# A change to a kernel

A Trainium2 kernel in Tile. Each change is traced through the code before it is run; then its result is given, and at the end why.

## The inputs

From the reference program:

~~~python
D_MODEL = 1024
BATCH = 1
SEQ = 256
DEPTH = 1
N_META = 16
CHUNK = 128
Q_BLOCK = 128
PAD = CHUNK - N_META
D_SSD = 2 * D_MODEL
SSD_HEAD_DIM = 64
H_SSD = D_SSD // SSD_HEAD_DIM
SSD_GROUPS = 4
D_STATE = 128
CONV_K = 4
CONV_DIM = D_SSD + 2 * SSD_GROUPS * D_STATE
H_ATT = 16
ATT_HEAD_DIM = 64
D_ATT = H_ATT * ATT_HEAD_DIM
N_COLS = D_SSD + CONV_DIM + H_SSD + D_ATT + 3 * D_ATT + H_ATT + 2 * D_MODEL
EPS = 1e-6
DEPTH_2 = 2
CONV_CH = 512
N_HEADS = 8
HEAD_DIM = 64
ATTN_CH = N_HEADS * HEAD_DIM
D_MIX = CONV_CH + ATTN_CH
D_IN = 2 * CONV_CH + 3 * ATTN_CH
CONV_K_2 = 31
GRID_W = 64
WIN_R = 8
WIN_C = 16
Q_CB = 16
N_CB = GRID_W // Q_CB
BAND_C = Q_CB + WIN_C
D_FF = 2816
N_EXPERTS = 8
TOP_K = 2
D_FF_EXPERT = 3584
MOE_BLK = 128
N_DENSE = (DEPTH_2 + 1) // 2
N_MOE = DEPTH_2 // 2
D_PLE = 256
LN_EPS = 1e-5
DEEPNORM_ALPHA = (2.0 * DEPTH_2) ** 0.25
DEEPNORM_BETA = (8.0 * DEPTH_2) ** -0.25
_drawn_inputs = setup_inputs
def setup_inputs(seed=0):
    out = dict(first_inputs(seed))
    for name, value in second_inputs(seed + 1).items():
        if name != "x":
            out[name + "_2"] = value
    return out
def setup_inputs(seed=0):
    import zlib
    import numpy as np
    out = dict(_drawn_inputs(seed))
    spreads = {}
    factors = {'b_in_2': 5.729,
     'conv_b_2': 5.953,
     'conv_ln_g_2': 7.331,
     'conv_ln_b_2': 14.11,
     'rpb_2': 64.0,
     'ple_gate_b_2': 25.535,
     'b_out_2': 3.403}
    for name, (base, spread) in spreads.items():
        noise = np.random.default_rng([zlib.crc32(name.encode()), seed]).standard_normal(out[name].shape)
        drawn = base * np.exp(spread * noise) if base else spread * noise
        out[name] = __import__('jax').numpy.asarray(drawn.astype(out[name].dtype))
    for name, factor in factors.items():
        out[name] = (out[name] * factor).astype(out[name].dtype)
    return out
~~~

## The kernel

This version passes the check below. Parts that the changes do not touch are left out, as marked.

~~~python
from contextlib import ExitStack
import numpy as np
import concourse.bass as bass
import concourse.tile as tile
from concourse import mybir
F32 = mybir.dt.float32
F32R = mybir.dt.float32r
BF16 = mybir.dt.bfloat16
I32 = mybir.dt.int32
AF = mybir.ActivationFunctionType
OP = mybir.AluOpType
AX = mybir.AxisListType
PSUM = bass.MemoryType.PSUM
P = 128
D = 1024
NT = 2
KD = 8
META = 16
TALL = META + NT * P
UNIT = 2048
# ... lines 21 to 30 left out
NE = 8
FE = 3584
NJ = FE // 512
def _kt(w):
    k, n = w.shape
# ... lines 36 to 38 left out
def _cols(w):
    return [_flat(_kt(w[:, c:c + 256])) for c in range(0, w.shape[1], 256)]
def _rows(w, width):
    n = UNIT // width
    out = []
    for c in range(0, w.shape[1], width):
        t = _kt(w[:, c:c + width])
        out += [_flat(t[:, k:k + n]) for k in range(0, t.shape[1], n)]
# ... lines 47 to 87 left out
def _stream_moe(w1, w3, w2):
    out = np.empty((NE, 6 * NJ, P, UNIT), np.float32)
    for e in range(NE):
        for j in range(NJ):
# ... lines 92 to 95 left out
def _consts():
    i = np.arange(P)
    ident = np.eye(P)
# ... lines 99 to 105 left out
    return np.concatenate([ident, tri, stri, caus, sgn, iota, less], 1).astype(np.float32)
_, C_TRI, C_STRI, C_CAUS, C_SGN, C_IOTA, C_LESS = 0, 128, 256, 384, 512, 513, 641
# ... lines 108 to 116 left out
def _per_part(v):
    return np.ascontiguousarray(v.reshape(-1, P).T)
def _host(i):
    g = {k: np.asarray(v) for k, v in i.items()}
    a = {}
    w_in = g["w_in"][0]
    a["x"] = g["x"].reshape(NT, P, D)
    a["meta"] = g["meta_tokens"]
    a["ws"] = np.stack(_stream1(w_in, g["w_proj_ssd"][0], g["w_proj_att"][0], g["w_out"][0]))
    a["wdf"] = _flat(_kt(np.concatenate([w_in[:, O_DT:O_DT + 32], w_in[:, O_F:O_F + 16]], 1)))
    a["consts"] = _consts()
    cw = g["conv_w"][0]
    bdf = np.zeros((P, 1), np.float32)
    bdf[:32, 0] = g["dt_bias"][0]
    bdf[32:48, 0] = g["fgate_bias"][0]
    a["cols1"] = np.concatenate(
        [bdf, _per_part(g["conv_b"][0])] + [_per_part(cw[t]) for t in range(4)]
        + [_per_part(g["gate_bias"][0])], 1)
    a["rows1"] = np.concatenate([g["norm_pre"][0], g["ssd_norm"][0], g["norm_post"][0],
                                 g["a_log"][0], g["d_skip"][0]])[None]
    a["ws2"], a["cols2"], a["rows2"], a["rpb"], a["pT"] = [], [], [], [], []
    dr, dc = _rpb_index()
    for l in range(2):
        a["ws2"] += _stream_mix(g["w_in_2"][l], g["w_out_2"][l], g["ple_w_2"][l], g["ple_gate_w_2"][l])
        if l == 0:
            a["ws2"] += _stream_ffn(g["ffn_w1_2"][0], g["ffn_w3_2"][0], g["ffn_w2_2"][0])
        a["cols2"].append(np.concatenate(
            [_per_part(g["b_in_2"][l])] + [_per_part(g["conv_w_2"][l][t]) for t in range(31)]
            + [_per_part(g[n][l]) for n in ("conv_b_2", "conv_ln_g_2", "conv_ln_b_2")], 1))
        a["rows2"].append(np.stack([g[n][l] for n in ("b_out_2", "ln1_g_2", "ln1_b_2", "ple_gate_b_2",
                                                     "ln2_g_2", "ln2_b_2")]))
        t = np.pad(g["rpb_2"][l], ((0, 0), (0, 0), (0, 1)), constant_values=NEG)[:, dr, dc].reshape(4, 2, NT, P, NT * P)
        a["rpb"].append(t.transpose(0, 3, 1, 2, 4).reshape(4, P, 1024))
        a["pT"].append(_kt(np.ascontiguousarray(g["p_2"][l, 0].T)))
    a["ws2"], a["cols2"], a["rows2"], a["rpb"], a["pT"] = (
        np.stack(a[n]) for n in ("ws2", "cols2", "rows2", "rpb", "pT"))
    a["rows_in"] = np.stack([g["ln_in_g_2"], g["ln_in_b_2"]])
    a["wm"] = _stream_moe(g["moe_w1_2"][0], g["moe_w3_2"][0], g["moe_w2_2"][0])
    a["wr"] = np.concatenate([_flat(_kt(g["w_router_2"][0])), _per_part(g["ln2_g_2"][1]), _per_part(g["ln2_b_2"][1])], 1)
    return a
R_PRE, R_SSD, R_POST, R_AL = 0, 1024, 3072, 4096
def _steps(order):
    return [(e, order[:i].count(e)) for i, e in enumerate(order)]
def _moe_order(steps):
# ... lines 161 to 170 stand in the diff
WHOLE = [a + i for a in (0, 52) for i in (1, 2, 3, 4, 15, 16)]
FIXED = [e for e, _ in _moe_order(STEPS)].index(4)
class Unit:
    def __init__(self, raw, parts, width):
        self.raw = raw.rearrange("p (k c) -> p k c", c=width)
        self.parts = [[t.rearrange("p (k c) -> p k c", c=width) for t in p] for p in parts]
        self.n = UNIT // width
    def __call__(self, k, c=slice(None)):
        i, k = divmod(k, self.n // len(self.parts))
        return [t[:, k, c] for t in self.parts[i]]
class Kern:
    def __init__(self, tc, ctx, A, nring=(4, 3)):
        self.tc, self.nc, self.A, self.ctx = tc, tc.nc, A, ctx
        nc = self.nc
        self.dram = ctx.enter_context(tc.tile_pool(name="dram", bufs=1, space=bass.MemoryType.DRAM))
        self.const = ctx.enter_context(tc.tile_pool(name="const", bufs=1))
        self.rawp = ctx.enter_context(tc.tile_pool(name="rawp", bufs=nring[0]))
        self.splp = ctx.enter_context(tc.tile_pool(name="splp", bufs=HALVES * nring[1]))
        self.small = ctx.enter_context(tc.tile_pool(name="small", bufs=2))
        self.ps = ctx.enter_context(tc.tile_pool(name="ps", bufs=1, space=PSUM))
        self.hold = ctx.enter_context(ExitStack())
        self.x1 = self.hold.enter_context(tc.tile_pool(name="hold", bufs=1, side="right")).tile([P, NT, D], F32, name="ha")
        self.raws, self.spls = [self.rawp] * nring[0], [self.splp] * (HALVES * nring[1])
        self.ahead, self.ready = 2, []
        self.srcs = [(A["ws"][i],) for i in range(A["ws"].shape[0])]
        self.srcs += [(A["ws2"][i], i not in WHOLE) for i in range(A["ws2"].shape[0])]
        if "wm" in A:
            self.srcs += [(A["wm"][0, u], e in WIDE) for e, u in _moe_order(STEPS)[:FIXED]]
    def load_ident(self):
        self.cst = self.const.tile([P, N_CONST], F32, name="cst")
        self.nc.scalar.dma_start(self.cst[:, :P], self.A["consts"][:, :P])
        self.ident = self.cst[:, :P]
    def load_consts(self):
        nc, c = self.nc, self.cst
        nc.sync.dma_start(c[:, P:], self.A["consts"][:, P:])
        self.tri = c[:, C_TRI:C_TRI + P]
        self.stri = c[:, C_STRI:C_STRI + P]
        self.sgn = c[:, C_SGN:C_SGN + 1]
        self.ones = self.const.tile([P, P], F32, name="ones")
        nc.gpsimd.memset(self.ones, 1.0)
        self.identb = self.const.tile([P, P], BF16, name="identb")
        nc.vector.tensor_copy(self.identb, self.ident)
        self.nidentb = self.const.tile([P, P], BF16, name="nidentb")
        nc.vector.tensor_scalar(self.nidentb, self.ident, -1.0, None, op0=OP.mult)
# ... lines 215 to 218 left out
    def bank(self, shape, name):
        return self.ps.tile(shape, F32, name=name, bufs=2 if name == "tp" else 3)
    def prepare(self, src, split=True):
        nc = self.nc
        raw = self.next_of(self.raws).tile([P, UNIT], F32, name="raw")
        nc.sync.dma_start(raw, src)
        out, w = [], UNIT // HALVES
        for i in range(HALVES if split else 0):
# ... lines 227 to 229 left out
            x = raw[:, w * i:w * i + w]
            nc.scalar.copy(hi, x)
            nc.vector.tensor_sub(lo, x, hi.bitcast(F32))
            out.append((hi, lo))
        return raw, out
    def next_of(self, pools):
        pools.append(pools.pop(0))
        return pools[-1]
    def rows_unit(self, width):
        while self.srcs and len(self.ready) <= self.ahead:
            self.ready.append(self.prepare(*self.srcs.pop(0)))
        return Unit(*self.ready.pop(0), width)
    def cols_unit(self):
        return self.rows_unit(256)
# ... lines 244 to 248 left out
    def f_out(self, out, w, c, x, t0, t1):
        n = w.n
        for k in range(n):
# ... lines 252 to 254 left out
            else:
                self.nc.tensor.matmul(out, w.raw[:, k, c:c + P], x[2][:, k, t0:t1], start=k == 0, stop=k == n - 1)
    def t_out(self, outs, w, k0, x, t0, kall):
        n = w.n
        for tb in range(NT):
            for k in range(n):
                kk = k0 + k
                s = slice(t0 + tb * P, t0 + (tb + 1) * P)
                self.mm3(outs[tb], x[0][:, kk, s], x[1][:, kk, s], *w(k),
                         kk == 0, kk == kall - 1)
    def t_jobs(self, jobs, x, t0=0):
        for tb in range(NT):
            s = slice(t0 + tb * P, t0 + (tb + 1) * P)
            for outs, w, ks in jobs:
                for k, kk, start, stop in ks:
                    if w.parts:
                        self.mm3(outs[tb], x[0][:, kk, s], x[1][:, kk, s], *w(k), start, stop)
                    else:
                        self.nc.tensor.matmul(outs[tb], x[2][:, kk, s], w.raw[:, k], start=start, stop=stop)
# ... lines 274 to 276 left out
    def rstd(self, v, n=P):
        nc = self.nc
        y, t, p = (self.small.tile([P, 2], F32, name="rs_" + c)[:n, :v.shape[1]] for c in "ytp")
        nc.vector.tensor_scalar(y.bitcast(I32), v.bitcast(I32), -0.5, 1597463007.0,
                                op0=OP.mult, op1=OP.add)
        def vyy():
            if v.shape[1] == 1:
# ... lines 284 to 295 left out
    def row(self, pool, src, off, n, name, bufs=None, eng=None):
# ... lines 297 to 300 left out
    def all_rows(self, src, r0, n, c0, width):
        w = src.shape[1]
# ... lines 303 to 310 left out
    def first_block(self):
        tc, nc, A = self.tc, self.nc, self.A
        with ExitStack() as ctx:
            ph = ctx.enter_context(tc.tile_pool(name="b1", bufs=1))
            u = (ph.tile([P, KD, TALL], F32R, name="uhi"), ph.tile([P, KD, TALL], F32R, name="ulo"))
            self.cols1 = ph.tile([P, 137], F32, name="cols1")
            with tc.tile_pool(name="dts", bufs=1, side="right") as rp:
                wdf = rp.tile([P, KD * 48], F32, name="wdf")
# ... lines 319 to 323 left out
            with tc.tile_pool(name="ssd", bufs=1, side="right") as sp:
                af = self.x1.rearrange("p a b -> p (a b)").rearrange("p (k t) -> p k t", t=NT * P)
                with tc.tile_pool(name="att", bufs=1) as ap:
# ... lines 327 to 333 left out
                p1 = yp.tile([P, KD, NT * P], F32, name="p1")
# ... lines 335 to 347 left out
            with tc.tile_pool(name="mrg", bufs=1, side="right") as mp:
# ... lines 349 to 356 left out
    def b1_norm(self, u, others):
        tc, nc, A = self.tc, self.nc, self.A
        with tc.tile_pool(name="nrm", bufs=1, side="right") as pool:
            xs = []
            self.load_ident()
            xm = pool.tile([META, D], F32, name="xm")
            for tb in range(NT):
                x = pool.tile([P, D], F32, name=f"x{tb}")
                nc.sync.dma_start(x, A["x"][tb])
                xs.append((x, P, META + tb * P))
                if tb == 0:
                    g = self.row(pool, A["rows1"], R_PRE, D, "gpre", eng=nc.sync)
                    nc.sync.dma_start(xm, A["meta"])
                    xs.append((xm, META, 0))
            others()
            self.load_consts()
            for x, n, c0 in xs:
# ... lines 374 to 376 left out
                for h in range(2):
                    tp = self.bank([P, 4, P], "tp")
                    for k in range(4):
                        nc.tensor.transpose(tp[:, k, :n], xn[:, (4 * h + k) * P:(4 * h + k + 1) * P],
                                            self.ident[:n, :n])
                    self.split(u[0][:, 4 * h:4 * h + 4, c0:c0 + n], u[1][:, 4 * h:4 * h + 4, c0:c0 + n],
                               tp[:, :, :n])
    def b1_dt(self, sc, rp, u, raw, al):
# ... lines 385 to 391 left out
        with tc.tile_pool(name="dt", bufs=1, side="right") as pool:
            hi = pool.tile([P, KD, N], F32R, name="wdfh")
            lo = pool.tile([P, KD, N], F32R, name="wdfl")
            self.split(hi, lo, raw.rearrange("p (k c) -> p k c", c=N))
            acc = self.bank([P, TALL], "acc")[:N]
            for k in range(KD):
                self.mm3(acc, hi[:, k], lo[:, k], u[0][:, k], u[1][:, k], k == 0, k == KD - 1)
# ... lines 399 to 418 left out
            for c, (a, b) in enumerate(cks):
                nc.tensor.transpose(tp[:b - a, c, :], x[:, a:b], self.ident[:N, :N])
# ... lines 421 to 425 left out
        sm = self.bank([P, 8, 32], "sm")
# ... lines 427 to 472 left out
        for src, dst, n, ck in ((nckn, self.rnck, 16, cks),
                                (acs[:, 1:], self.racs, 32, ((0, P), (P, 2 * P)))):
            tp = self.bank([P, TALL], "tp")
            for c, (a, b) in enumerate(ck):
                nc.tensor.transpose(tp[:n, a:b], src[:b - a, c], self.ident[:b - a, :b - a])
# ... lines 478 to 480 left out
    def conv_tile(self, sp, ps, m, out):
        nc, c = self.nc, self.cols1
        w = [c[:, 25 + 24 * t + m:26 + 24 * t + m] for t in range(4)]
        acc = sp.tile([P, TALL], F32, name="cacc", bufs=2)
        nc.scalar.activation(acc, ps, AF.Identity, bias=c[:, 1 + m:2 + m], scale=w[3])
        for d in (1, 2, 3):
            nc.vector.scalar_tensor_tensor(acc[:, d:], ps[:, :TALL - d], w[3 - d], acc[:, d:],
                                           op0=OP.mult, op1=OP.add)
        th = sp.tile([P, TALL], F32, name="cth", bufs=1)
        nc.scalar.activation(th, acc, AF.Tanh, scale=0.5)
        nc.vector.scalar_tensor_tensor(out, th, 1.0, acc, op0=OP.add, op1=OP.mult)
    def b1_xbc(self, sp, g, u):
# ... lines 493 to 501 left out
        tp = self.bank([P, 4, P], "tp")
        nc.tensor.transpose(tp[:META, 0, :], bc[:, 0, :META], self.ident)
        nc.tensor.transpose(tp[:, 1, :], bc[:, 0, META:META + P], self.ident)
# ... lines 505 to 507 left out
        for j in range(4):
# ... lines 509 to 514 left out
            xf.append(x)
        xt = sp.tile([P, 3, 512], F32, name="xt", bufs=2)
        for c, (a, b) in enumerate(cks):
            n = b - a
            tp = self.bank([P, 4, P], "tp")
            for j in range(4):
                nc.tensor.transpose(tp[:n, j, :], xf[j][:, a:b], self.ident)
            nc.scalar.copy(xt[:n, c], tp[:n].rearrange("p a b -> p (a b)"))
        return bc, bt, xt
    def b1_z(self, sp, g, u):
        nc = self.nc
        zw = sp.tile([P, NT, 512], F32, name="zw", bufs=2)
        zp = [self.bank([P, 512], "acc") for _ in range(NT)]
        for k0 in (0, 4):
            w = self.rows_unit(512)
            self.t_out(zp, w, k0, u, META, KD)
# ... lines 531 to 534 left out
    def b1_ssd(self, sp, g, parts, zw, y):
# ... lines 536 to 539 left out
        hs = slice(8 * g, 8 * g + 8)
        def hb(t, n=P):
            return t[:n, hs][:, :, None].to_broadcast([n, 8, 64])
# ... lines 543 to 556 left out
        for c in (1, 2):
# ... lines 558 to 585 left out
            for j in range(4):
                nc.tensor.transpose(tp[:, j], yt[:, j * P:(j + 1) * P], self.ident)
            tt = slice((c - 1) * P, c * P)
            self.split(y[0][:, 4 * g:4 * g + 4, tt], y[1][:, 4 * g:4 * g + 4, tt], tp)
    def b1_qkv(self, ap, g, u):
# ... lines 591 to 599 left out
        for dst, t0 in ((q, META), (k, 0), (v, 0)):
            w = self.cols_unit()
            for j in range(2):
                acc = self.bank([P, TALL], "acc")[:, t0:]
                self.f_out(acc, w, j * P, u, t0, TALL)
                if dst is q:
                    for e in range(2):
                        r = slice(64 * e, 64 * e + 64)
                        nc.scalar.activation(q[r, j, e], acc[r], AF.Copy, scale=-0.125)
                else:
                    nc.scalar.copy(dst[:, j], acc)
        for c, (s0, s1) in enumerate(cks):
            n = s1 - s0
            tp = self.bank([P, 2, P], "tp")
            for j in range(2):
                nc.tensor.transpose(tp[:n, j, :], v[:, j, s0:s1], self.ident)
# ... lines 616 to 623 left out
    def b1_att(self, ap, g, q, k, vt, z, a):
        nc = self.nc
        last = None
        for hd in range(5):
            if hd < 4:
                new = self.b1_logits(ap, g, hd, q, k)
            if last:
# ... lines 631 to 636 left out
                for tb, L in enumerate(last):
                    nc.tensor.transpose(tpm[:, tb], L[:, :META], self.ident)
                    nc.tensor.transpose(tpx[:, tb], L[:, META:META + P], self.ident)
                    if tb:
                        nc.tensor.transpose(tpx[:, 2], L[:, META + P:], self.ident)
# ... lines 642 to 652 left out
    def b1_logits(self, ap, g, hd, q, k):
# ... lines 654 to 660 left out
        for tb in range(NT):
# ... lines 662 to 673 left out
            out.append(L)
        return out
    def b1_merge(self, mp, yp, u, y, af, p1):
# ... lines 677 to 680 left out
        mhi = mp.tile([P, KD, T], F32R, name="mhi")
        mlo = mp.tile([P, KD, T], F32R, name="mlo")
        for m in range(KD):
            w = self.rows_unit(P)
# ... lines 685 to 688 left out
        for j in range(4):
# ... lines 690 to 692 left out
            for e in range(2):
# ... lines 694 to 698 left out
                nc.scalar.activation(mhi[:, m], t, AF.Copy, scale=0.5)
                nc.vector.scalar_tensor_tensor(mlo[:, m], t, 0.5, mhi[:, m].bitcast(F32),
                                               op0=OP.mult, op1=OP.subtract)
        outs = [[self.ps.tile([P, 512], F32, name="sm" if c * tb else "acc", bufs=3) for tb in range(NT)]
# ... lines 703 to 709 left out
        for some in ([(0, 0)], [(0, 4), (1, 0), (1, 4)]):
            self.t_jobs([(outs[c], self.rows_unit(512), [(k, k0 + k, k0 + k == 0, k0 + k == KD - 1) for k in range(4)])
                         for c, k0 in some], (mhi, mlo))
        for tb in range(NT):
            for c in range(2):
                cc = slice(512 * c, 512 * c + 512)
                nc.scalar.activation(scr, outs[c][tb], AF.Square, accum_out=ss[:, tb, c:c + 1])
                nc.vector.tensor_mul(self.x1[:, tb, cc], outs[c][tb], gp[:, cc])
# ... lines 718 to 750 left out
    def to_f(self, h, tb, hT):
        for q in range(2):
            tp = self.bank([P, 4, P], "tp")
            for k in range(4):
                self.nc.tensor.transpose(tp[:, k], h[:, (4 * q + k) * P:(4 * q + k + 1) * P], self.ident)
# ... lines 756 to 760 left out
    def second_block(self, hT, out):
# ... lines 762 to 764 left out
        wr = keep.tile([P, KD * (NE + 2)], F32, name="wr")
        nc.scalar.dma_start(wr, self.A["wr"])
        self.gb = wr[:, KD * NE:]
        self.wr = tuple(keep.tile([P, KD, NE], F32R, name=n) for n in ("wrh", "wrl"))
        for l in range(2):
            if l:
                self.split(*self.wr, wr[:, :KD * NE].rearrange("p (k e) -> p k e", e=NE))
# ... lines 772 to 784 left out
    def ple_prod(self, l):
        phi, plo = self.p
        self.pw = self.hp.tile([P, NT, D], F32, name="pw")
        w = self.rows_unit(D)
# ... lines 789 to 798 left out
        else:
            self.pb = [self.row(self.hp, self.A["rows2"], (6 * l + 3) * D + 512 * c, 512, n)
                       for c, n in enumerate(("pT", "phi"))]
    def transposed(self):
        return tuple(self.hp.tile([P, KD, NT * P], F32 if n == "hh" else F32R, name=n) for n in ("hhi", "hlo", "hh"))
    def mix(self, l, h, hT, h1):
# ... lines 805 to 807 left out
        with ExitStack() as ctx:
            mp = ctx.enter_context(tc.tile_pool(name="mix", bufs=1, side="right"))
# ... lines 810 to 838 left out
            def logits(hd):
                Ls.append(self.nb_logits(mp, hd, q, k, A["rpb"][l]))
# ... lines 841 to 858 left out
            vp = [self.bank([P, 512], "acc") for _ in range(NT)]
            for k0 in (0, 4):
                w = self.rows_unit(512)
                self.t_out(vp, w, k0, hT, 0, KD)
            for tb in range(NT):
                nc.scalar.copy(v[:, tb], vp[tb])
            cat = (mp.tile([P, KD, T], F32R, name="cathi"), mp.tile([P, KD, T], F32R, name="catlo"))
# ... lines 866 to 869 left out
            for t in range(31):
                for m in range(4):
                    w = cl[:, 20 + m + 4 * t:21 + m + 4 * t]
                    if t == 0:
                        nc.scalar.activation(cv[:, m], u[:, m, 0:T], AF.Copy, scale=w)
# ... lines 875 to 883 left out
            for tb in range(NT):
                tp = self.bank([P, 4, P], "sm")
                for m in range(4):
                    nc.tensor.transpose(tp[:, m], cv[:, m, tb * P:tb * P + P], self.ident)
                self.layer_norm(tp.rearrange("p a b -> p (a b)"), cn[:, tb], None, None, n=512)
            for m in range(4):
                tp = self.bank([P, T], "sm")
                for tb in range(NT):
                    nc.tensor.transpose(tp[:, tb * P:tb * P + P], cn[:, tb, m * P:m * P + P], self.ident)
# ... lines 893 to 897 left out
                nc.scalar.activation(cat[0][:, m], s, AF.Copy, scale=0.5)
                nc.vector.scalar_tensor_tensor(cat[1][:, m], s, 0.5, cat[0][:, m].bitcast(F32),
                                               op0=OP.mult, op1=OP.subtract)
            outs = [[self.ps.tile([P, 512], F32, name="sm" if c * tb else "acc", bufs=3) for tb in range(NT)]
                    for c in range(2)]
            for k0 in (4, 0):
                self.t_jobs([(outs[c], self.rows_unit(512), [(k, k0 + k, k0 + k == 4, k0 + k == 3) for k in range(4)])
                             for c in range(2)], cat)
            nT = self.transposed()
            with tc.high_priority():
                for tb in range(NT):
                    for c in range(2):
                        cc = slice(512 * c, 512 * c + 512)
                        nc.vector.tensor_add(r[:, tb, cc], r[:, tb, cc], outs[c][tb])
# ... lines 912 to 914 left out
    def nb_logits(self, mp, hd, q, k, rpb):
# ... lines 916 to 922 left out
        for tb in range(NT):
# ... lines 924 to 933 left out
            nc.scalar.activation(L, L, AF.Copy, scale=sm)
            out.append(L)
        return out
    def nb_out(self, mp, hd, L, v, cl, cat):
# ... lines 938 to 943 left out
        tp = self.bank([P, 2, T], "tp")
        for tb in range(NT):
            for c in range(2):
                nc.tensor.transpose(tp[:, c, tb * P:tb * P + P], L[tb][:, c * P:c * P + P], self.ident)
# ... lines 948 to 956 left out
    def ple(self, h, hT, r, pb, pgs):
        nc, A = self.nc, self.A
        for c in range(2):
            outs = [self.bank([P, 512], "acc") for _ in range(NT)]
            self.t_jobs([(outs, self.rows_unit(512), [(k, k0 + k, k0 + k == 0, k0 + k == KD - 1) for k in range(4)])
                         for k0 in (0, 4)], hT)
            cc = slice(512 * c, 512 * c + 512)
            for tb in range(NT):
                t = pgs[:, tb]
                nc.vector.tensor_add(t, outs[tb], pb[c])
# ... lines 967 to 970 left out
    def dense(self, l, h, hT, h2):
        tc, nc, A = self.tc, self.nc, self.A
        T = NT * P
        with ExitStack() as ctx:
# ... lines 975 to 978 left out
            g2 = self.rowk(A["rows2"], (6 * l + 4) * D)
# ... lines 980 to 982 left out
            for j in range(FF // 256):
                w1 = self.cols_unit()
                w3 = self.cols_unit()
                for e in range(2):
# ... lines 987 to 990 left out
                    nc.scalar.activation(s, p1, AF.Silu)
# ... lines 992 to 995 left out
            outs = [[self.ps.tile([P, 512], F32, name="sm" if c * tb else "acc", bufs=3) for tb in range(NT)]
                    for c in range(2)]
            for i, n in ((0, 8), (8, 8), (16, 8), (24, 8), (32, 12)):
                jobs = []
                for j in range(i, i + n, 4):
                    w = self.rows_unit(512)
                    for q in range(4):
                        c, k = divmod(j + q, KF)
                        jobs.append((outs[c], w, [(q, k, k == 0, k == KF - 1)]))
                self.t_jobs(jobs, (ghi, glo))
            nT = self.transposed()
            with tc.high_priority():
                for tb in range(NT):
                    for c in range(2):
                        cc = slice(512 * c, 512 * c + 512)
                        nc.vector.tensor_add(r[:, tb, cc], r[:, tb, cc], outs[c][tb])
                    self.layer_norm(r[:, tb], h2[:, tb], g2, b2)
                    self.to_f(h2[:, tb], tb, nT)
            return nT
    def moe(self, l, h, hT, out):
        tc, nc, A = self.tc, self.nc, self.A
        mm = nc.tensor.matmul
        with ExitStack() as ctx:
            raw2 = ctx.enter_context(tc.tile_pool(name="raw2", bufs=3))
            mp = ctx.enter_context(tc.tile_pool(name="moe", bufs=1))
            self.gat = ctx.enter_context(tc.tile_pool(name="gat", bufs=1))
            self.xgs, self.xns, self.ohs = [], [self.gat] * 2, [self.gat] * 2
# ... lines 1023 to 1030 left out
            with tc.high_priority():
# ... lines 1032 to 1034 left out
                for k in range(KD):
                    self.mm3(lp, wrh[:, k], wrl[:, k], hT[0][:, k], hT[1][:, k], k == 0, k == KD - 1)
# ... lines 1037 to 1039 left out
                for tb in range(NT):
                    nc.tensor.transpose(lq[:, tb], lt[:, tb * P:tb * P + P], self.ident[:NE, :NE])
# ... lines 1042 to 1044 left out
                for tb in range(NT):
# ... lines 1046 to 1053 left out
                    nc.vector.tensor_reduce(sel[:, tb], gt, axis=AX.X, op=OP.add)
# ... lines 1055 to 1067 left out
                nc.vector.tensor_reduce(mx, lg, axis=AX.X, op=OP.max, negate=True)
# ... lines 1069 to 1071 left out
                nc.vector.tensor_reduce(gs, gate, axis=AX.X, op=OP.add)
# ... lines 1073 to 1087 left out
            nc.vector.tensor_reduce(rank, gt, axis=AX.X, op=OP.add)
# ... lines 1089 to 1091 left out
            def choose(dst, src, ind, n):
                nc.vector.tensor_mul(eq[:, :n], ind, src[:, None, :].to_broadcast([P, n, NE]))
                nc.vector.tensor_reduce(dst, eq[:, :n], axis=AX.X, op=OP.add)
# ... lines 1095 to 1106 left out
            nc.vector.tensor_reduce(whof[:, NE + MORE:], ovf, axis=AX.X, op=OP.add)
            order = rt.tile([P, NE + 1], F32, name="order")
            choose(order[:, :NE], ovf[:, :NE], self.less, NE)
            nc.vector.tensor_reduce(order[:, NE:], ovf[:, :NE], axis=AX.X, op=OP.add)
# ... lines 1111 to 1113 left out
            def overflowing(dst, src):
                some = rt.tile([P, NE + 1], F32, name="some", bufs=2)
# ... lines 1116 to 1121 left out
                nc.vector.tensor_reduce(dst[0], each, axis=AX.X, op=OP.add)
# ... lines 1123 to 1125 left out
            posp = mp.tile([P, NT, NE + 1 + MORE], F32, name="posp")
            gatep = mp.tile([P, NT, NE + 1 + MORE], F32, name="gatep")
            for tb in range(NT):
                choose(posp[:, tb, :NE], pos[:, tb], perm, NE)
                choose(gatep[:, tb, :NE], gate[:, tb], perm, NE)
                overflowing((posp[:, tb, NE + 1:], caps), posp[:, tb, :NE])
                overflowing((gatep[:, tb, NE + 1:], None), gatep[:, tb, :NE])
            nc.vector.tensor_scalar(posp[:, :, NE:NE + 1], posp[:, :, 1:2], -128.0, None, op0=OP.add)
            nc.vector.tensor_copy(gatep[:, :, NE:NE + 1], gatep[:, :, 1:2])
            r = h
            self.ple(h, hT, r, self.pb, self.x1[:, :, :512])
            self.t = thi, tlo
            first = self.gather(gate, first, oh)
            rctx2.close()
            self.hctx.close()
            self.hold.close()
            raw4 = ctx.enter_context(tc.tile_pool(name="raw4", bufs=1, side="right"))
            self.raws = [raw4] + self.raws
            self.ahead = 3
            self.mp = ctx.enter_context(tc.tile_pool(name="exp", bufs=1, side="right"))
            self.xgs, self.xns, self.ohs = [], [self.gat] * 2, [self.gat] * 2
            def narrow():
                self.raws = [p for p in self.raws if p is not raw3]
            def widen():
                rctx.close()
                more = ctx.enter_context(tc.tile_pool(name="more", bufs=1, side="right"))
                self.xgs = [more] * 4
                self.xns = [more] * 3 + self.xns
                self.ohs = [more] * 4 + self.ohs
                self.ya = more
            es = [nc.sync.value_load(who[0:1, i:i + 1], min_val=0, max_val=NE - 1) for i in range(1, NE)]
            self.srcs += [(A["wm"][0, u] if e == 0 else self.wsrc(es[e - 1], u), e in WIDE)
                          for e, u in _moe_order(STEPS)[FIXED:]]
            a, b, q = P, P // 2, P // 4
            fin, stats, gb = [], [], []
            def rows():
                for i in range(2):
                    t = self.ya.tile([P, D], F32, name=f"y{5 + i}")
                    for c in range(2):
                        acc = self.bank([P, 4, P], "acc")
                        for k in range(4):
                            at = KD * i + 4 * c + k
                            mm(acc[:, k], self.gb[:, at:at + 1].to_broadcast([P, P]), self.ident, start=True, stop=True)
                        nc.scalar.copy(t[:, 512 * c:512 * c + 512], acc.rearrange("p a b -> p (a b)"))
                    gb.append(t)
                fin.extend(self.ya.tile([P, D], F32, name=n) for n in ("y7", "y8"))
                stats.append(self.mp.tile([P, NT, 2, 6], F32, name="stats"))
            def done(sums):
                self.last_norm(r, sums, fin, stats[0], *gb, out)
            self.passes(posp, gatep, STEPS, r, first, [
                {4: [(4, b)]}, {1: [(1, a), (NE, b)], 5: [(5, b)]},
                {6: [(6, q)], 7: [(7, q)]}, {2: [(2, a)]}, {3: [(3, a)]}], (NE, 4, 5, 6, 7), {2: narrow, 3: widen, len(STEPS) - NJ + 2: rows}, done)
            n = nc.values_load(who[0:1, NE + MORE:], min_val=0, max_val=MORE)
            with ExitStack() as some:
# ... lines 1180 to 1188 stand in the diff
        xs = []
        for c in range(2):
            xs.append(next(sums))
            for tb in range(NT):
                nc.vector.bn_stats(st[:, tb, c], xs[c][tb])
        mv = self.small.tile([P, NT, 2], F32, name="mv2", bufs=1)
        for tb in range(NT):
            nc.vector.bn_aggr(mv[:, tb], st[:, tb].rearrange("p a b -> p (a b)"))
        v = self.small.tile([P, NT], F32, name="lnv2", bufs=1)
        nc.vector.tensor_scalar(v, mv[:, :, 1], LN_EPS, None, op0=OP.add)
        r = self.rstd(v)
        for tb in range(NT):
            mu, rr = mv[:, tb, 0:1], r[:, tb:tb + 1]
            if tb == 0:
                o = out[tb][:, 768:]
                m = self.small.tile([P, 1], F32, name="lnm")
                nc.vector.scalar_tensor_tensor(m, mu, -1.0, rr, op0=OP.mult, op1=OP.mult)
                nc.scalar.activation(o, xs[1][tb][:, 256:], AF.Identity, scale=rr, bias=m)
                nc.vector.tensor_mul(o, o, g[:, 768:])
                nc.vector.tensor_add(o, o, b[:, 768:])
            for c in range(2):
                n = 512 - 256 * (c > tb)
                s = slice(512 * c, 512 * c + n)
                o = out[tb][:, s]
                nc.vector.scalar_tensor_tensor(o, xs[c][tb][:, :n], mu, g[:, s], op0=OP.subtract, op1=OP.mult)
                nc.vector.scalar_tensor_tensor(o, o, rr, b[:, s], op0=OP.mult, op1=OP.add)
                nc.sync.dma_start(dst[tb][:, cc[c]], out[tb][:, cc[c]])
        for tb in range(NT):
            nc.scalar.copy(x[:, tb, cc[1]], xs[1][tb])
    def wsrc(self, e, u):
        return self.A["wm"][bass.ds(e, 1), u].rearrange("a p c -> (a p) c")
    def one_hot(self, pos, group):
        oh = self.gat.tile([P, NT, 2 * P], F32R, name="oh")
        at = 0
        for e, n in sum(group.values(), []):
            for tb in range(NT):
                self.nc.vector.tensor_scalar(oh[:, tb, at:at + n], self.iota[:, :n], pos[:, tb, e:e + 1], None,
                                             op0=OP.is_equal)
            at += n
        return oh
    def gather(self, gate, group, oh):
        nc = self.nc
        mm = nc.tensor.matmul
# ... lines 1232 to 1238 stand in the diff
            for i, src in enumerate(self.t):
                acc = self.bank([P, 2, 2 * P], "acc")
                for q in range(2):
                    for tb in range(NT):
                        mm(acc[:, q, :width], src[:, tb, (k + q) * P:(k + q + 1) * P], oh[:, tb, :width],
                           start=tb == 0, stop=tb == 1)
                for (_, n), at, x in zip(blocks, starts, xs):
                    src, dst = acc[:, :, at:at + n], x[i if n == P else 0][:, k:k + 2]
                    if n == P or i == 0:
                        nc.scalar.copy(dst, src)
                    else:
                        nc.vector.tensor_add(dst, dst, src)
        gp = self.bank([P, 3], "sm")
        out = []
        for i, ((e, n), at, x) in enumerate(zip(blocks, starts, xs)):
            tp = self.bank([P, NT, P], "tp")
            for tb in range(NT):
                o = oh[:, tb, at:at + n].bitcast(F32)
                for a in range(0, P, n):
                    mm(tp[a:a + n, tb], o, self.ident, start=True, stop=True)
                    mm(gp[a:a + n, i:i + 1], o, gate[:, tb, e:e + 1], start=tb == 0, stop=tb == 1)
            ohT = self.turn_of(self.ohs, [P, NT, P], "ohT")
            nc.scalar.copy(ohT, tp)
            out.append((e, x, ohT, gsl[:, i:i + 1]))
        nc.vector.tensor_copy(gsl[:, :len(blocks)], gp[:, :len(blocks)])
        return {e: [out.pop(0) for _ in b] for e, b in group.items()}
    def turn_of(self, pools, shape, name, dtype=F32R):
        pool = self.next_of(pools)
        return pool.tile(shape, dtype, name=name, bufs=pools.count(pool))
    def passes(self, pos, gate, steps, r, got, groups, aside=(), events={}, done=None):
        todo, left, ys = None, None, {}
        groups = list(groups)
        for i, step in enumerate(steps + [None]):
            new = None
            if i in events:
                events[i]()
            for e, _ in steps[i:i + (3 if i > 5 else 1)]:
                if e not in got:
                    got.update(self.gather(gate, groups[0], self.one_hot(pos, groups.pop(0))))
# ... lines 1278 to 1284 stand in the diff
                left = None
            if not step:
                break
            if todo:
                e, j, gs = todo
                if j == 0:
                    ys[e] = [self.ya.tile([P, D], F32, name=f"y{7 if b[0] == 4 else b[0]}") if b[0] in aside else
                             [self.bank([P, 512], "sm") for _ in range(2)] for b in got[e]]
                    ys[e] = [[y[:, :512], y[:, 512:]] if b[0] in aside else y for y, b in zip(ys[e], got[e])]
                here = [b[0] in aside for b in got[e]]
                self.down(ys[e], gs, j, here, (0,))
                later()
                self.down(ys[e], gs, j, here, (1,))
                if j == NJ - 1:
                    left = self.scaled(ys[e], got[e])
            else:
                later()
            todo = new
        done(self.last_sums(r, todo, ys, got, aside))
    def last_sums(self, r, todo, ys, got, aside):
        nc = self.nc
        e, j, gs = todo
        here = [b[0] in aside for b in got[e]]
        cc = [slice(512 * i, 512 * i + 512) for i in range(2)]
        def scatter(c, parts):
            for tb in range(NT):
                for i, (_, ohT, t) in enumerate(parts):
                    nc.tensor.matmul(outs[tb], ohT[:, tb], t, start=c == 0 and i == 0, stop=i == len(parts) - 1)
                if c == 0:
                    nc.vector.tensor_add(r[:, tb, cc[0]], r[:, tb, cc[0]], outs[tb])
        self.down(ys[e], gs, j, here, (0,))
        outs = [self.bank([P, 512], "acc") for _ in range(NT)]
        parts = self.scaled(ys[e], got[e], (0,))
        self.down(ys[e], gs, j, here, (1,), {1: lambda: scatter(0, parts)})
        yield [r[:, tb, cc[0]] for tb in range(NT)]
        outs = [self.bank([P, 512], n) for n in ("acc", "sm")]
        for tb in range(NT):
            nc.tensor.matmul(outs[tb], self.ident, r[:, tb, cc[1]], start=True, stop=False)
        with self.tc.high_priority():
# ... lines 1324 to 1373 stand in the diff
            self.mm3(out, x[0][:, kx], x[1][:, kx], *w(k), first and k == 0, last and k == n - 1)
        else:
            s = x[0].shape[-1]
            m = P // s
            h = s * (k % m)
            self.nc.tensor.matmul(out[h:h + s], x[0][:, kx], w.raw[:, k], start=first and k < m,
# ... lines 1380 to 1386 stand in the diff
            for y, g, a in list(zip(outs, gs, aside))[::1 if c == 0 else -1]:
                for k in range(4):
                    self.pair(y[c], g, k, w, k, a or j == 0, a or j == NJ - 1, 4)
                    if k in between:
                        between[k]()
            for y, o, a in zip(ys, outs, aside):
                if not a:
                    continue
                if j == 0:
                    nc.scalar.copy(y[c], o[c])
                else:
                    nc.vector.tensor_add(y[c], y[c], o[c])
    def scaled(self, ys, blocks, halves=(0, 1)):
        nc, mp = self.nc, self.mp
        out = []
        for c in halves:
            for y, (_, _, ohT, gate) in zip(ys, blocks):
                yh = mp.tile([P, 512], F32R, name="yh", bufs=2)
                yl = mp.tile([P, 512], F32R, name="yl", bufs=2)
                nc.scalar.activation(yh, y[c], AF.Copy, scale=gate)
                nc.vector.scalar_tensor_tensor(yl, y[c], gate, yh.bitcast(F32), op0=OP.mult, op1=OP.subtract)
                out += [(c, ohT, yh), (c, ohT, yl)]
        return out
    def scatter(self, parts, r):
        nc = self.nc
        for c in range(2):
            some = [p for p in parts if p[0] == c]
            for tb in range(NT):
                acc = self.bank([P, 512], "acc")
                for i, (_, ohT, t) in enumerate(some):
                    nc.tensor.matmul(acc, ohT[:, tb], t, start=i == 0, stop=i == len(some) - 1)
                cc = slice(512 * c, 512 * c + 512)
                nc.vector.tensor_add(r[:, tb, cc], r[:, tb, cc], acc)
def _program(tc, A, out):
    with ExitStack() as ctx:
        k = Kern(tc, ctx, A)
        k.second_block(k.first_block(), out)
def kernel(**inputs):
    import concourse.bacc as bacc
    from concourse.bass_utils import run_bass_kernel_spmd
    arrays = {k: np.ascontiguousarray(v) for k, v in _host(inputs).items()}
    nc = bacc.Bacc("TRN2", target_bir_lowering=False, num_devices=1, dynamic_dma_scratch_size=SCRATCH)
    aps = {k: nc.dram_tensor(f"in_{k}", v.shape, mybir.dt.from_np(v.dtype), kind="ExternalInput").ap()
           for k, v in arrays.items()}
    out = nc.dram_tensor("out_0", (NT, P, D), F32, kind="ExternalOutput").ap()
# ... lines 1432 to 1435 left out
~~~

## The check

Each version is built for the chip and then run in the instruction-level simulator with its race detector on. The run must end, and the outputs must be finite and agree with the reference within bounds. A version can fail by a data race, a semaphore race, a deadlock, NaN or inf, wrong values, a read of memory that it has not written, or a refusal by the build. The simulator fills memory that was never written with NaN and refuses most reads of bytes that still belong to an earlier tile. Tile gives a tile its slot at its first write; tiles of one tag take their slots in the order in which the code first writes them, while other ready work may be reordered; a deadlock over slots is found when the kernel is built.

## Change 1, to the kernel above

~~~diff
--- before.py
+++ after.py
@@ -161,10 +161,11 @@
     out = []
     for i in range(len(steps) + 1):
         if i < len(steps):
-            out += [(steps[i][0], 6 * steps[i][1] + t) for t in range(4)]
+            out += [(steps[i][0], 6 * steps[i][1] + t) for t in ((0, 2, 1, 3) if steps[i][0] in TURNS else range(4))]
         if i:
             out += [(steps[i - 1][0], 6 * steps[i - 1][1] + t) for t in (4, 5)]
     return out
+TURNS = (0, 1, 4, 5, 6, 7)
 STEPS = _steps((0, 0, 0, 4, 0, 4, 0, 4, 0, 4, 0, 4, 4, 4) + (1, 5, 6) * NJ + (2, 7) * NJ + (3,) * NJ)
 WIDE = (1, 2, 3)
 MORE = 5
@@ -1180,9 +1181,9 @@
                 for i in range(MORE):
                     some.enter_context(tc.If(n > i))
                     e = nc.sync.value_load(who[0:1, NE + i:NE + i + 1], min_val=0, max_val=NE - 1)
-                    steps = _steps((0,) * NJ)
+                    steps = _steps((2,) * NJ)
                     self.srcs, self.ready = [(self.wsrc(e, u),) for _, u in _moe_order(steps)], []
-                    self.passes(posp, gatep, steps, r, {}, [{0: [(NE + 1 + i, a)]}], done=done)
+                    self.passes(posp, gatep, steps, r, {}, [{2: [(NE + 1 + i, a)]}], done=done)
     def last_norm(self, x, sums, out, st, g, b, dst):
         nc = self.nc
         cc = [slice(512 * i, 512 * i + 512) for i in range(2)]
@@ -1232,7 +1233,7 @@
         blocks = sum(group.values(), [])
         starts = [sum(n for _, n in blocks[:i]) for i in range(len(blocks) + 1)]
         width = starts[-1]
-        gsl = self.gat.tile([P, 3], F32, name="gsl", bufs=2)
+        gsl = self.gat.tile([P, 3], F32, name="gsl", bufs=5)
         xs = [tuple(self.turn_of(self.xgs, [P, KD, P], "xg") for _ in range(2)) if n == P else
               (self.turn_of(self.xns, [P, KD, n], "xn", F32),) for _, n in blocks]
         for k in range(0, KD, 2):
@@ -1278,7 +1279,7 @@
             later = None
             if step:
                 e, j = step
-                out, later = self.hidden([b[1] for b in got[e]])
+                out, later = self.hidden([b[1] for b in got[e]], e in TURNS)
                 new = (e, j, out)
             if left:
                 self.scatter(left, r)
@@ -1324,50 +1325,72 @@
             parts = self.scaled(ys[e], got[e], (1,))
             scatter(1, parts)
         yield outs
-    def hidden(self, xs):
+    def hidden(self, xs, turns):
         nc, mp = self.nc, self.mp
-        hs = [[], []]
-        for i in range(2):
-            accs = [self.bank([P, 512], "acc") for _ in xs]
-            for k0 in (0, 4):
-                w = self.rows_unit(512)
-                for x, acc in list(zip(xs, accs))[::1 if k0 == 0 else -1]:
+        if turns:
+            hs = self.products(xs)
+        else:
+            accs = []
+            for i in range(2):
+                accs.append(self.bank([P, 512], "acc"))
+                for k0 in (0, 4):
+                    w = self.rows_unit(512)
                     for k in range(4):
-                        self.pair(acc, x, k0 + k, w, k, k0 == 0, k0 + 4 == KD, 4)
-                if i == 1 and k0 == 0:
-                    sums = [self.turned(s, 4, x[0].shape[-1]) if len(x) == 1 else None for x, s in zip(xs, hs[0])]
-            for x, acc in zip(xs, accs):
-                if len(x) == 1 or i == 0:
-                    t = mp.tile([P, 512], F32, name="eg", bufs=3)
-                    nc.scalar.activation(t, acc, AF.Copy if len(x) == 1 else AF.Silu)
-                    acc = t
-                hs[i].append(acc)
+                        self.pair(accs[i], xs[0], k0 + k, w, k, k0 == 0, k0 + 4 == KD, 4)
+            hs = [accs]
+        for h in hs:
+            t = mp.tile([P, 512], F32, name="eg", bufs=3)
+            nc.scalar.activation(t, h[0], AF.Copy if len(h) == 1 else AF.Silu)
+            h[0] = t
         out = []
         def later():
-            for x, s, t, g in zip(xs, *hs, sums):
-                if len(x) == 2:
+            for x, h in zip(xs, hs):
+                if len(h) == 2:
+                    nc.vector.tensor_mul(h[0], *h)
+                tp = self.bank([P, 4, P], "tp")
+                for k in range(4):
+                    i = nc.tensor.transpose(tp[:, k], h[0][:, k * P:k * P + P], self.ident)
+                    if k == 0:
+                        self.tc.keep_in_program_order(i)
+                if len(h) == 2:
                     gh, gl = (mp.tile([P, 4, P], F32R, name="egs", bufs=4) for _ in range(2))
-                    nc.vector.tensor_mul(s, s, t)
-                    tp = self.bank([P, 4, P], "tp")
-                    for k in range(4):
-                        t = nc.tensor.transpose(tp[:, k], s[:, k * P:k * P + P], self.ident)
-                        if k == 0:
-                            self.tc.keep_in_program_order(t)
                     self.split(gh, gl, tp)
                     out.append((gh, gl))
                 else:
-                    nc.scalar.activation(g, g, AF.Silu)
-                    nc.vector.tensor_mul(g, g, self.turned(t, 2, x[0].shape[-1]))
-                    out.append((g,))
+                    out.append((self.gated(tp, x[0].shape[-1]),))
         return out, later
-    def turned(self, a, bufs, n):
-        tp = self.bank([P, 4, P], "tp")
-        for k in range(4):
-            i = self.nc.tensor.transpose(tp[:, k], a[:, k * P:k * P + P], self.ident)
-            if k == 0:
-                self.tc.keep_in_program_order(i)
-        g = self.mp.tile([P, 4, n], F32, name=f"g{bufs}", bufs=bufs)
-        self.nc.vector.tensor_reduce(g, tp.rearrange("p k (h s) -> p k s h", s=n), axis=AX.X, op=OP.add)
+    def products(self, xs):
+        hs = [[self.bank([P, 512], "acc") for _ in x] for x in xs]
+        for k0 in (0, 4):
+            ws = [self.rows_unit(512) for _ in range(2)]
+            for x, h in list(zip(xs, hs))[::1 if k0 == 0 else -1]:
+                if len(x) == 2:
+                    for w, acc in zip(ws, h):
+                        for k in range(4):
+                            self.pair(acc, x, k0 + k, w, k, k0 == 0, k0 + 4 == KD, 4)
+                    continue
+                n = x[0].shape[-1]
+                m = P // n // 2
+                for k in range(0, 4, m):
+                    for i, w in enumerate(ws):
+                        for q in range(m):
+                            at = P // 2 * i + n * q
+                            self.nc.tensor.matmul(h[0][at:at + n], x[0][:, k0 + k + q], w.raw[:, k + q],
+                                                  start=k0 + k == 0, stop=k0 + k + m == KD)
+        return hs
+    def gated(self, tp, n):
+        nc = self.nc
+        g = self.mp.tile([P, 4, n], F32, name="g4", bufs=4)
+        if n == 64:
+            s = self.mp.tile([P, 4, n], F32, name="g2", bufs=2)
+            nc.scalar.activation(s, tp[:, :, :n], AF.Silu)
+            nc.vector.tensor_mul(g, s, tp[:, :, n:])
+        else:
+            s = self.mp.tile([P, 8, n], F32, name="g2", bufs=2)
+            nc.vector.tensor_reduce(s, tp.rearrange("p k (b h s) -> p (k b) s h", b=2, s=n), axis=AX.X, op=OP.add)
+            s = s.rearrange("p (k b) s -> p k b s", b=2)
+            nc.scalar.activation(s[:, :, 0], s[:, :, 0], AF.Silu)
+            nc.vector.tensor_mul(g, s[:, :, 0], s[:, :, 1])
         return g
     def pair(self, out, x, kx, w, k, first, last, n):
         if len(x) == 2:
@@ -1380,7 +1403,7 @@
                                   stop=last and k >= n - m)
     def down(self, ys, gs, j, aside, halves=(0, 1), between={}):
         nc = self.nc
-        outs = [[self.ps.tile([P, 512], F32, name=n, bufs=3) for n in ("acc", "sm")] if a else y
+        outs = [[self.ps.tile([P, 512], F32, name=n, bufs=3) for n in ("sm", "acc")] if a else y
                 for y, a in zip(ys, aside)]
         for c in halves:
             w = self.rows_unit(512)
~~~

### Trace

1. The hunks, in order.
- `_moe_order`: for experts in `TURNS` the four up-projection units stream as t = 0, 2, 1, 3. `TURNS = (0, 1, 4, 5, 6, 7)` is new.
- Overflow loop: the step label goes from 0 to 2, in `steps` and in the group key.
- `gather`: `gsl` goes from `bufs=2` to `bufs=5`.
- `passes`: `hidden` receives `e in TURNS`.
- `hidden`, `products`, `gated` replace `hidden` and `turned`. They touch PSUM tags `acc` (3 slots) and `tp` (2), SBUF tags `eg`, `egs`, `g4`, `g2`, and the unit ring.
- `down`: the aside outputs swap tags, so c = 0 is `sm` and c = 1 is `acc`.

2. Unit order. The old code read i = 0 at k0 = 0, 4, then i = 1 at k0 = 0, 4. So t0 and t1 are w1 rows 0-3 and 4-7, and t2 and t3 are w3. `products` takes two units per k0: (t0, t2), then (t1, t3). That gives `ws[0]` = w1 and `ws[1]` = w3 for each K half. The non-turn branch keeps the order 0..3 and reads only `xs[0]`. Do the non-turn experts have one block with a hi/lo pair? `{2: [(2, a)]}`, `{3: [(3, a)]}` and the overflow group are single blocks of width P, so `xs[0]` is the whole list. In the overflow loop, label 2 is outside `TURNS` for both the stream and `hidden`. `TURNS` is a module global read at call time, and `FIXED` is computed after it is defined. The count of units before expert 4 is unchanged.

3. Does expert 0 fit `products`? The shape of `first` is left out. Both x lengths are handled, and the raw weights used by the narrow path exist in every `Unit`. A pair block of an unsplit unit would need `w.parts`. `e in WIDE` is false for expert 0 and is untouched, so its blocks must already have been narrow, because `pair` with `len(x) == 2` calls `w(k)`.

4. Narrow matmuls, n = 64: m = 128 // 64 // 2 = 1. For k = 0..3, i = 0 writes `h[0][0:64]` and i = 1 writes `h[0][64:128]`. `start` holds at k0 + k = 0 and `stop` at k0 + k + 1 = 8. Does the second `start` clear the first group's bits? The Trainium skill, "PSUM — Partial Sum Buffer", states that the first matmul of a group clears bits over the bank only in the quadrants it writes. Partitions 0-63 are quadrants 0-1 and partitions 64-127 are quadrants 2-3, so the groups are independent. All these matmuls use K = 128 rows, so they are column tiles and not row tiles.

5. Narrow matmuls, n = 32: m = 2, k = 0, 2. `at` = 0, 32 for w1 and 64, 96 for w3, with K block `k0 + k + q`.
- First trip: k0 + k = 0, and all four quadrants start.
- Middle trip: k0 = 4, k = 0 adds blocks 4 and 5.
- Last trip: 4 + 2 + 2 = 8 sets `stop`, with blocks 6 and 7.
Quadrant q = 0 sums blocks 0, 2, 4, 6 and q = 1 sums 1, 3, 5, 7. All 128 partitions are written before the `Copy` into `eg`.

6. `gated`. After the transposes, `tp[:, k, c]` has column c equal to the former partition. For n = 64, columns 0-63 are the w1 product and 64-127 the w3 product, so `g = silu(w1 x) * (w3 x)`. For n = 32, the column is b·64 + h·32 + s, which matches `at = 64 i + 32 q`. Merging `(k b)` is regular, since the k stride 128 is twice the b stride 64. The reduce over h adds the two partial sums. `tensor_mul(g, s, tp[:, :, n:])` has one PSUM input, which is the limit the same PSUM page gives. The ScalarE read of `tp` precedes the VectorE read through `s`, so the two do not meet on the bank. `g2` is 4·64·4 = 8·32·4 = 1024 bytes, the size it had for n = 64 before.

7. `acc` slots for expert 1, blocks (1, 128) and (NE, 64). `products` takes A and B for the wide block and C for the narrow one, which is all 3 slots. First writes go A, B, C in code order. Are the previous holders released first? Those are the `down` tiles for c = 1 and the hidden accumulators of the steps before, or, at expert 1's first step, the `acc` tiles of the `gather` before it, all read by ScalarE or VectorE copies and adds that need no new `acc` slot. After `products`, A is freed by the Silu and C by the Copy, and neither waits on later PE work. B lives until `tensor_mul(h[0], *h)` in `later`.

8. Between those points comes `down(..., (0,))`. At the steps where `left` is set, `scatter(left, r)` cycles four `acc` tiles through the free slots, each released by its `tensor_add`. `down` with c = 0 now writes the aside block to `sm`. The call also creates an `acc` tile for c = 1 that it never writes, and such a tile gets no slot. With `halves=(1,)` after `later`, the `acc` tile is written once B is released or another slot is free, so `acc` shows no cycle.

9. `sm` slots. A non-aside expert holds 2 `sm` banks across its seven steps. In the phase (1, 5, 6), block 1 holds two and the aside blocks NE, 5 and 6 use the third in turn, each released by its copy or add before the next. Previously c = 1 used that slot in the same way. At a boundary, for example expert 1 to 2, expert 1's last `down` runs at expert 2's step j = 0 with `left = scaled(...)` directly after, and expert 2's `ys` is first written later. The same holds from 0 to 1 and from 2 to 3. Could `gp` in `gather` ask for a fourth? It is released by the `tensor_copy` to `gsl`. That copy needed a `gsl` slot, and in the main pass there are six gathers against 5 slots: the sixth reuses expert 0's, which is long finished. No `down` call has two aside blocks, as far as the printed groups show.

10. `eg`, `g4` and the ring. A step makes at most 2 `eg` tiles against 3 slots, read in the same step's `later`. `g4` makes one tile per narrow block, read by the next step's `down`, with 4 slots. The ring now needs two units live together. For expert 1, the narrow block reads `ws[0].raw` and `ws[1].raw` alternately, so 2 raw slots are needed. `nring=(4, 3)` gives 4 raw slots and 3 split sets. For their slots, prefetched units wait on releases of older units only, and their splits sit on ScalarE and VectorE ahead of nothing the current matmuls need. The pool make-up after `narrow` is partly left out.

11. `last_sums` for expert 3 has no aside block, so the tag swap does not reach it. SBUF growth is three extra `gsl` slots of small size.

12. Forecast. The indices, accumulation flags and slot counts all closed. The riskiest new access is the pair of interleaved groups in one bank, `h[0][at:at + n]`, and `at = P // 2 * i + n * q` keeps them in disjoint quadrants. The remaining exposure is a slot deadlock on `acc` at exactly three live tiles, or in the unit ring, which the printed lines do not produce. The version is expected to pass.

Verdict before the run: it passes the check (chance of passing: 77 in 100).

### Result

The version passed the check. It also gave the right result on a Trainium2 chip.

## Why change 1 passed

A near version deadlocked:

~~~text
DeadlockException: Deadlock detected!
Tile gsl_14737 (needed by I-14796, InstTensorCopy from kernel.py::1264) is waiting for a slot of tag 'gsl' (without tag= or offset=, a tile's tag is its name) of pool 'gat' (bufs=2); all of that tag's slots are held by gsl_11167, gsl_13204.
Tile sm_14865 (needed by I-14869, InstMatmult from kernel.py::1402) is waiting for a slot of tag 'sm' (without tag= or offset=, a tile's tag is its name) of pool 'ps' (bufs=3); all of that tag's slots are held by sm_13672, sm_13673, sm_14788.
[cut]
~~~

From that version to this one:

~~~diff
--- before.py
+++ after.py
@@ -1234,5 +1234,5 @@
         starts = [sum(n for _, n in blocks[:i]) for i in range(len(blocks) + 1)]
         width = starts[-1]
-        gsl = self.gat.tile([P, 3], F32, name="gsl", bufs=2)
+        gsl = self.gat.tile([P, 3], F32, name="gsl", bufs=5)
         xs = [tuple(self.turn_of(self.xgs, [P, KD, P], "xg") for _ in range(2)) if n == P else
               (self.turn_of(self.xns, [P, KD, n], "xn", F32),) for _, n in blocks]
~~~

The weakest place was a slot cycle between `sm` and `gsl`. The `down` hunk moves the aside output for c = 0 onto `sm`. A non-aside expert holds two of the three `sm` slots across its steps, so the aside tile and `gp = self.bank([P, 3], "sm")` in `gather` share the third. `gp` is released only by `nc.vector.tensor_copy(gsl[:, :len(blocks)], gp[:, :len(blocks)])`, which needs a `gsl` slot.

With `bufs=2` the message shows gsl_14737, needed by a copy, waiting on gsl_11167 and gsl_13204. It also shows sm_14865, needed by a matmul, waiting on sm_13672, sm_13673 and sm_14788. Likely sm_14788 is `gp`, the consecutive pair is a held `ys`, and the matmul is the aside output of `down`. A `gsl` slot frees only after `scaled` reads its gate, which follows those `down` matmuls, so the cycle closes.

The check gives the rule that a slot is taken at first write, and the tiles in the message here hold theirs until their last reader. With `bufs=5` the copy gets a slot at once. The original kernel passed with `bufs=2`, with the c = 0 aside output on `acc` and the c = 1 aside output on `sm`; no run isolates what kept it outside this cycle.

The interleaved groups in one bank hold because `at = P // 2 * i + n * q` keeps them in disjoint quadrants (the Trainium skill, "PSUM — Partial Sum Buffer").

The trace in hindsight. Step 9 decided it: it followed `gp` to the `gsl` copy and counted the main pass's six gathers (`first` plus five groups) against 5 slots, the sixth reusing expert 0's. One statement in step 9 is false, without effect on its conclusion: expert 1's last `down` does not run at expert 2's step j = 0. By `STEPS`, it runs one step after expert 1's last step, at expert 5's last step, and expert 6's last step still comes before expert 2's first. Likewise the last `down` of experts 0 and 2 runs at a step of expert 4 and of expert 7. The two `sm` banks are thus released earlier than the step says. Step 12 ranked the shared bank, `acc` and the unit ring as the exposures and omitted the `sm`/`gsl` cycle that stopped the near version; the trace never tested `bufs=2`. Step 2 inferred the w1/w3 unit order from the old loop, with `_stream_moe` left out. Step 3 inferred expert 0's block shape from left-out lines, and step 10 rested on a partly left-out pool make-up. The pass in the check and on the chip settles the doubts on `acc` at three live tiles and on the ring, for these inputs.

To carry over. When a change moves a PSUM tile onto a tag whose slots are nearly all held, list each holder's releasing instruction and check whether it needs a slot of another tag whose own release comes after the newly waiting matmul.
